# A change to a kernel

A Trainium2 kernel in raw Bass. Each change is traced through the code before it is run; then its result is given, and at the end why.

## The inputs

From the reference program:

~~~python
D_MODEL = 1024
BATCH = 1
SEQ = 1024
DEPTH = 1
GRID_W = 64
CTX_LEN = 256
MIX_W = D_MODEL
GDN_W = MIX_W // 2
GDN_DK = 128
GDN_DV = 128
GDN_HEADS = GDN_W // GDN_DV
SSM_W = MIX_W - GDN_W
SSM_HEADDIM = 64
SSM_HEADS = SSM_W // SSM_HEADDIM
SSM_GROUPS = 2
SSM_STATE = 128
SHORT_CONV = 3
CHUNK = 64
D_FF = ((8 * D_MODEL // 3 + 127) // 128) * 128
FFN_CONV = 3
EPS = 1e-6
GDN_SPLITS = (GDN_HEADS * GDN_DK, GDN_HEADS * GDN_DK, GDN_HEADS * GDN_DV, GDN_W, 2 * GDN_HEADS, 2 * GDN_HEADS)
SSM_SPLITS = (SSM_W, SSM_W, SSM_GROUPS * SSM_STATE, SSM_GROUPS * SSM_STATE, 2 * SSM_HEADS)
IN_DIM = sum(GDN_SPLITS) + sum(SSM_SPLITS)
GDN_CONV_CH = 2 * GDN_HEADS * GDN_DK + GDN_HEADS * GDN_DV
SSM_CONV_CH = SSM_W + 2 * SSM_GROUPS * SSM_STATE
D_RNN = 1024
RNN_BLOCKS = 8
RNN_BLOCK_W = D_RNN // RNN_BLOCKS
CONV_W = 4
LRU_C = 8.0
N_HEADS = 8
QK_NOPE = 128
QK_ROPE = 64
QK_DIM = QK_NOPE + QK_ROPE
V_DIM = 128
Q_LORA = 256
KV_LORA = 256
ROPE_THETA = 10000.0
Q_BLOCK = 128
def setup_inputs(seed=0):
    out = dict(first_inputs(seed))
    for name, value in second_inputs(seed + 1).items():
        if name != "x":
            out[name + "_2"] = value
    return out
def setup_inputs(seed=0):
    import zlib
    import numpy as np
    out = dict(_drawn_inputs(seed))
    spreads = {}
    factors = {'ctx': 3.374,
     'c_ctx': 3.836,
     'gdn_norm_g': 2.763,
     'ssm_conv_b': 3.003,
     'ssm_norm_g': 2.704,
     'ffn_conv_b': 3.46,
     'lru_ba_2': 64.0,
     'lru_bx_2': 38.251,
     'q_norm_g_2': 4.246,
     'kv_norm_g_2': 2.754,
     'qk_norm_q_g_2': 4.05,
     'qk_norm_k_g_2': 4.253,
     'router_bg_2': 18.594,
     'router_be_2': 15.554,
     'conv_b_2': 4.267}
    for name, (base, spread) in spreads.items():
        noise = np.random.default_rng([zlib.crc32(name.encode()), seed]).standard_normal(out[name].shape)
        drawn = base * np.exp(spread * noise) if base else spread * noise
        out[name] = jnp.asarray(drawn.astype(out[name].dtype))
    for name, factor in factors.items():
        out[name] = (out[name] * factor).astype(out[name].dtype)
    return out
~~~

## The kernel

This version passes the check below. Parts that the changes do not touch are left out, as marked.

~~~python
import numpy as np
from contextlib import ExitStack, contextmanager
import concourse.bass as bass
from concourse import mybir
from concourse.alu_op_type import AluOpType as ALU
F32 = mybir.dt.float32
I32 = mybir.dt.int32
U32 = mybir.dt.uint32
ACT = mybir.ActivationFunctionType
AX = mybir.AxisListType
P = 128
BANK = 512
D = 1024
KT = D // P
SEQ, CTX = 1024, 256
NX, NC = SEQ // P, CTX // P
NT = NX + NC
T = SEQ + CTX
# ... lines 19 to 26 left out
FT = DFF // P
GRID = 64
NH, NOPE, ROPE, DV = 8, 128, 64, 128
QK = NOPE + ROPE
LORA = 256
LT = LORA // P
# ... lines 33 to 71 left out
STAGE_NUMBERS = iter(range(1 << 30))
@contextmanager
def stage(nc, *names):
    number = next(STAGE_NUMBERS)
    sems = [nc.alloc_semaphore(f"{n}_s{number}") for n in names]
# ... lines 77 to 81 left out
    at = first
# ... lines 83 to 97 left out
def front(nc, S, io, x_stage, h, high, low, pj):
    GROUP, N_W, N_U, FIRST = BANK, 3, 3, 4
    with ExitStack() as ctx, stage(
# ... lines 101 to 103 left out
        rows_in, w_in = sems[:NT], sems[NT:NT + N_W]
# ... lines 105 to 247 left out
SLOTS = NT + NC
# ... lines 249 to 273 left out
        self.ws, self.ws_high, self.ws_low = [tile(f"ws_{n}", 32) for n in ("raw", "high", "low")]
        self.raw, self.high, self.low = [tile(f"first_{n}", P) for n in ("raw", "high", "low")]
def projections(nc, S, io, tri, high, low, pj):
    tiles = projection_tiles()
    MODS, M0 = 4 * KT, 2 * KT
    N, RING = len(tiles), 4
# ... lines 280 to 282 left out
    turned = [m for m, t in enumerate(tiles) if t.turns]
    stored = [m for m, t in enumerate(tiles) if t.feat is not None]
    convs = [m for m, t in enumerate(tiles) if t.conv is not None]
    with ExitStack() as ctx, stage(
# ... lines 287 to 290 left out
        w_in = sems[0:2]
        high_taken, w_split = sems[2:4]
        chunk_done, free = sems[4:7], sems[7:10]
        (convolved, activated, squared, summed, norms_taken, rooted, turn_done, turn_free) = sems[10:18]
        feat_out, tok_out = sems[18:22], sems[22:24]
        small_turned, small_taken, gates_in, act_done, gates_done, cols_full, cols_taken, cols_exp, rows_turned, rows_taken, record_done, gates_out, zeroed, mod_in0, mod_in1, c_in, c_ready, mod_used, chain = sems[24:]
# ... lines 297 to 300 left out
        parts = [(pj.high, pj.low), (tile("w_high1", [P, KT, P]), tile("w_low1", [P, KT, P]))]
# ... lines 302 to 304 left out
        raw, con = tile("raw", [P, 2, W2]), tile("con", [P, 2, W2])
        act_t = [tile(f"act{b}", [P, T]) for b in range(RING)]
        sq = tile("sq", [P, T])
# ... lines 308 to 685 left out
        self.S, self.H = tile(f"S{d}", GW), tile(f"H{d}", GW)
# ... lines 687 to 691 left out
def recurrences(nc, S, acc):
    names = DIRECTION_SEMS
    with ExitStack() as ctx, stage(nc, *[f"{n}_{d}" for d in range(2) for n in names], "chain", "zeroed",
                                *GATE_SEMS) as sems:
        sem = [DirectionSems(sems[d * len(names):(d + 1) * len(names)]) for d in range(2)]
        chain, zeroed = sems[2 * len(names):2 * len(names) + 2]
# ... lines 698 to 755 left out
        with nc.Block() as block:
# ... lines 757 to 969 left out
            def _(act):
# ... lines 971 to 978 left out
                def raw(s, d):
# ... lines 980 to 1314 left out
def rounded(ap):
    return ap.bitcast(mybir.dt.float32r)
def feature_tiles(w_dram):
    return w_dram.rearrange("(k p) m -> p k m", p=P)
class Source:
    def __init__(self, high, x, low):
        self.high, self.x, self.low = high, x, low
# ... lines 1322 to 1330 left out
def mix_out(nc, S, io, acc, mix, h, w_first, ff_parts, xT, spare, stream, ps_ff):
    FIRST = SEQ // (2 * P)
    with ExitStack() as ctx, stage(nc, "in0", "in1", "w_in0", "w_in1", "w_high_done", "w_split", "x_weighted", "y_gated", "o_gated", "summed",
# ... lines 1334 to 1341 left out
        loaded, w_in = [in0, in1], [w_in0, w_in1]
        tile = lambda n, shape: ctx.enter_context(nc.sbuf_tensor(n, shape, F32))
        w = w_first + [(tile(f"w_out_high{m}", [P, KT, P]), tile(f"w_out_low{m}", [P, KT, P])) for m in range(2, KT)]
        raw = [spare[:, 2 + b, :].rearrange("p (k c) -> p k c", c=P) for b in range(2)]
# ... lines 1346 to 1355 left out
        sq, y_rows = sqr, [y_row, acc_sq]
# ... lines 1357 to 1650 left out
IN2_X, IN2_Y, IN2_CQ, IN2_PE, IN2_GA, IN2_GB = 0, 1024, 2048, 2560, 2624, 3648
# ... lines 1652 to 1661 left out
def feed_forward(nc, S, io, parts, h, hidden, gu, xT, u, spare, stream, ps, tables, w_head, place):
    GATED, sets = 2 * FT, 4
    PARTS = [(0, 8), (8, 7), (15, 7)]
    N = GATED + len(PARTS) * KT
# ... lines 1666 to 1678 left out
    with ExitStack() as ctx, stage(nc, "w_in0", "w_in1", "high_taken", "w_split", "tile_done", "free0", "free1", "free2", "free3", "convolved", "activated", "zeroed", "slot_read", "hid_high", "hid_low", "x_in",
# ... lines 1680 to 1687 left out
        w_in, free = [w_in0, w_in1], [free0, free1, free2, free3]
# ... lines 1689 to 1691 left out
        raw = [as_weights(spare[:, 1 + b, :]) for b in range(2)]
# ... lines 1693 to 1702 left out
        lat, sq = spare, place
# ... lines 1704 to 1710 left out
        with nc.Block() as block:
            @block.sync
            def _(sp):
                for t in range(2, TOTAL):
                    if t >= 4:
                        sp.wait_ge(w_split, t - 3)
                    view, n = weights(t)
                    sp.dma_start(raw_of(t)[:, 0:n, :], view).then_inc(w_in[t % 2], 16)
                    if t == GATED:
                        sp.wait_ge(tile_done, GATED)
                        sp.dma_start(xT[:, :, :], stream).then_inc(x_in, 16)
                    if t == N + 2:
                        sp.wait_ge(tile_done, N)
                        sp.dma_start(ints, io["positions"][0, :].partition_broadcast(P)).then_inc(pos_in, 16)
                        sp.dma_start(w_head[:, :, :, :], io["w_head"][0]).then_inc(head_in, 16)
                sp.wait_ge(head_in, 16)
            @block.gpsimd
            def _(pool):
# ... lines 1729 to 1735 left out
                for t in range(2, TOTAL):
                    high, low = parts[t % 2]
                    n = weights(t)[1]
                    pool.wait_ge(w_in[t % 2], 16 * (t // 2))
                    pool.wait_ge(tile_done, t - 1)
                    nc.gpsimd.tensor_copy(rounded(high[:, 0:n, :]), raw_of(t)[:, 0:n, :]).then_inc(high_taken, 1)
                    pool.wait_ge(high_taken, t - 1)
                    nc.gpsimd.tensor_tensor(rounded(low[:, 0:n, :]), raw_of(t)[:, 0:n, :], high[:, 0:n, :], ALU.subtract).then_inc(w_split, 1)
                    if NORM + 3 <= t < NORM + 2 + KT:
                        collect(t - NORM - 2)
                pool.wait_ge(lat_squared, LT + 1)
                nc.gpsimd.tensor_tensor(sq[:, 1, :], sq[:, 1, :], sq[:, 2, :], ALU.add).then_inc(keys_joined, 1)
            @block.tensor
            def _(pe):
# ... lines 1750 to 1756 left out
                for t in range(N):
# ... lines 1758 to 1761 left out
                    if t >= 2:
                        pe.wait_ge(w_split, t - 1)
# ... lines 1764 to 1777 left out
                    last.then_inc(tile_done, 1)
                def token_sums():
                    wait_taken(pe, N - 1)
# ... lines 1781 to 1784 left out
                    last.then_inc(summed, 1)
# ... lines 1786 to 1790 left out
                def factor_spread():
                    pe.wait_ge(scaled, 1)
                    wait_taken(pe, N - 2)
# ... lines 1794 to 1809 left out
                def query_sums(m):
                    pe.wait_ge(lat_squared, LT + 2 + m)
# ... lines 1812 to 1819 left out
                for i in range(UN):
                    pe.wait_ge(w_split, N + i - 1)
                    if i < 2:
                        wait_taken(pe, N + i - sets)
# ... lines 1824 to 1840 left out
                    last.then_inc(tile_done, 1)
# ... lines 1842 to 1851 left out
            def _(act):
                def slots(part):
                    first, n = PARTS[part]
                    for k in range(n):
# ... lines 1856 to 1859 left out
                        else:
                            act.wait_ge(tile_done, LAST[part] + 1)
                        nc.scalar.activation(rounded(hidden.high[:, k, :]), gu[:, first + k, :], ACT.Copy).then_inc(hid_high, 1)
                act.wait_ge(zeroed, 1)
                for f in range(FT + 1):
# ... lines 1865 to 1867 left out
                    if f < FT:
                        act.wait_ge(tile_done, 2 * f + 1)
# ... lines 1870 to 1881 left out
                for m in range(KT):
                    wait_taken(act, NORM + m)
                    act.dma_start(stream[:, m, :], xT[:, m, :]).then_inc(x_out[m], 16)
                    if m >= 2:
                        act.wait_ge(collected, 2 * (m - 2) if m > 2 else 2)
                    nc.scalar.activation(squares[2 * (m % 2)], xT[:, m, :], ACT.Square).then_inc(squared, 1)
                    nc.scalar.activation(squares[2 * (m % 2) + 1], xT[:, m, :], ACT.Square, scale=S.vec[:, fg + m:fg + m + 1]).then_inc(squared, 1)
                    u_part(m)
                def latent(i):
                    act.wait_ge(tile_done, N + i + 1)
                    rows, out = ROPE if i == 0 else P, lat_ps[i % 2]
                    nc.scalar.activation(halves(sq[0:rows, i, :]), out[0:rows, :, :], ACT.Square).then_inc(lat_squared, 1)
# ... lines 1894 to 1906 left out
                nc.scalar.activation(rot[:, :], ang, ACT.Sin).then_inc(turned, 1)
# ... lines 1908 to 1913 left out
            def _(dve):
                link = Chain(dve, chain)
                ts, tt, stt = nc.vector.tensor_scalar, nc.vector.tensor_tensor, nc.vector.scalar_tensor_tensor
                def low(part):
                    first, n = PARTS[part]
                    for k in range(n):
                        dve.wait_ge(hid_high, slots_before[part] + k + 1)
                        tt(rounded(hidden.low[:, first + k, :]), gu[:, first + k, :], hidden.high[:, k, :], ALU.subtract).then_inc(hid_low, 1)
                nc.vector.memset(grid[:, :, :], 0.0).then_inc(zeroed, 1)
                for f in range(FT):
# ... lines 1924 to 1938 left out
                    dve.wait_ge(tile_done, 2 * f + 2)
# ... lines 1940 to 1943 left out
                def u_low_part(m):
                    dve.wait_ge(u_high, m + 1)
                    tt(rounded(u.low[:, m, :]), u.x[:, m, :], u.high[:, m, :], ALU.subtract).then_inc(u_low, 1)
                for t in range(GATED, N):
# ... lines 1948 to 1950 left out
                    dve.wait_ge(tile_done, t + 1)
# ... lines 1952 to 1955 left out
                    if t >= NORM:
                        wait_taken(dve, t)
                        ts(u.x[:, m, :], xT[:, m, :], both[:, m:m + 1], None, ALU.mult).then_inc(u_formed, 1)
# ... lines 1959 to 1967 left out
                dve.wait_ge(summed, 1)
                ts(den[:, 0, :], SUMS[:, 0:NX], 1.0 / D, EPS, ALU.mult, ALU.add)
                ts(st[:, 0, :], SUMS[:, 0:NX], 1.0 / D, EPS, ALU.mult, ALU.add).then_inc(mean_done, 1)
# ... lines 1971 to 1975 left out
                ts(st[:, 1, :], st[:, 1, :], 1.0 / D, EPS, ALU.mult, ALU.add).then_inc(mean_done, 1)
# ... lines 1977 to 1994 left out
                dve.wait_ge(turned, 1)
# ... lines 1996 to 2007 left out
                dve.wait_ge(lat_free, LT + 1)
                for m in range(LT):
                    tt(halves(lat[:, m, :]), halves(lat[:, m, :]), SPREAD[:, :, :], ALU.mult)
                dve.wait_ge(q_summed, LT)
                link(stt(den[:, 2, :], SUMS[:, 2 * NX:3 * NX], 1.0 / LORA, den[:, 0, :], ALU.mult, ALU.add))
                link(stt(den[:, 2, :], SUMS[:, 3 * NX:4 * NX], 1.0 / LORA, den[:, 2, :], ALU.mult, ALU.add))
                ts(tok[:, 0:NX], den[:, 2, :], EPS, None, ALU.mult)
HEAD_UNITS = [("k", 0), ("k", 1), ("q", 0), ("q", 1), ("q_rope", 0), ("q_rope", 1), ("keys", 0), ("keys", 1), ("v", 0), ("v", 1)]
UNITS_AT = {0: (0, 1), 1: (2, 3), 2: (4, 5), 3: (6, 7), 4: (8,), 5: (9,)}
SUMS_AT = {3: 0, 4: 4}
# ... lines 2018 to 2023 stand in the diff
    rot, kr, tok = tables.rot, tables.kr, tables.tok
# ... lines 2025 to 2044 stand in the diff
        tr, po, pj = bank("tr", 2), bank("po"), [bank(f"pj{b}") for b in range(2)]
        q_n, q_r, k_n, k_r = [lambda h, i=i: qk[:, h % 2, i, :] for i in range(4)]
        half = lambda c: slice(c * BANK, (c + 1) * BANK)
        with nc.Block() as block:
            @block.sync
            def _(sp):
                for h in range(1, NH):
# ... lines 2052 to 2057 stand in the diff
                    kind, c = HEAD_UNITS[j]
                    n = UPH * h + j
                    out, W = pj[n % 2], weights_of(h)
                    if j == 0 and h:
                        pe.wait_ge(w_in[h % 2], 16 * ((h + 1) // 2))
                    if n >= 2:
                        pe.wait_ge(free[n % 2], n // 2)
                    if kind in ("q", "q_rope", "k"):
                        i, first = {"q": (0, LT), "q_rope": (1, LT), "k": (2, 0)}[kind]
                        for m in range(LT):
                            last = nc.tensor.matmul(out[:, :], W[:, m, i, :], lat[:, first + m, half(c)], start=(m == 0), stop=(m == LT - 1))
                    elif kind == "v":
                        for t in range(4):
                            for m in range(LT):
                                at = (4 * c + t) * P
                                last = nc.tensor.matmul(out[:, t * P:(t + 1) * P], lat[:, m, at:at + P], W[:, m, 3, :],
# ... lines 2074 to 2077 left out
                    last.then_inc(unit_done, 1)
                def sums(h, first):
# ... lines 2080 to 2082 left out
                    if first:
                        last.then_inc(summed, 1)
                def scores(u):
# ... lines 2086 to 2089 left out
                    if u >= 2:
                        pe.wait_ge(exp_done, u - 1)
# ... lines 2092 to 2096 left out
                    if u == 0:
                        pe.wait_ge(mask_ready, 1)
                    nc.tensor.matmul(sc[u % 2][:, q_cols], rounded(one[:, :]), rounded(mask[:, :]), start=False, stop=True).then_inc(scores_done, 1)
                def turn(u):
                    pe.wait_ge(probs_done, u + 1)
                    if u >= 1:
                        pe.wait_ge(turned_out, u)
                    for t in range(units[u][1] + 1):
                        last = nc.tensor.transpose(tr[:, t * P:(t + 1) * P], p[u % 2][:, t * P:(t + 1) * P], S.ident)
                    last.then_inc(turned, 1)
                def values(u):
                    h, b = units[u]
                    pe.wait_ge(turned_out, u + 1)
                    if u >= 1:
                        pe.wait_ge(o_copied, u)
                    for t in range(b + 1):
                        last = nc.tensor.matmul(po[:, 0:P], v[h % 2][:, t, :], pT[u % 2][:, t * P:(t + 1) * P], start=(t == 0), stop=(t == b))
                    last.then_inc(pv_done, 1)
# ... lines 2115 to 2123 left out
                for u in range(U + 1):
# ... lines 2125 to 2128 left out
                    if following:
                        for j in UNITS_AT.get(at, ()):
                            head_unit(h + 1, j)
                        if at in SUMS_AT:
                            pe.wait_ge(o_copied, u - 1)
# ... lines 2134 to 2141 left out
            def _(act):
                def head_unit(h, j):
# ... lines 2144 to 2146 left out
                    if kind in ("q", "k"):
                        i, to, g = {"q": (0, q_n, "q_g_nope"), "k": (2, k_n, "k_g_nope")}[kind]
                        act.wait_ge(unit_done, n + 1)
# ... lines 2150 to 2157 left out
                    elif kind == "q_rope":
                        act.wait_ge(unit_done, n + 1)
                        nc.scalar.activation(sq[0:ROPE, 1, half(c)], src[0:ROPE, :], ACT.Square).then_inc(rope_squared, 1)
# ... lines 2161 to 2163 left out
                def root(h):
# ... lines 2165 to 2167 left out
                    nc.scalar.activation(sq[:, 2, :], sq[:, 2, :], ACT.Sqrt, scale=1.0 / QK).then_inc(rooted, 1)
                    act.wait_ge(sums_taken, h + 1)
                    nc.scalar.activation(norm[:, h % 2, :], norm[:, h % 2, :], ACT.Sqrt).then_inc(rooted, 1)
                def exponential(u):
                    h, b = units[u]
                    n = (b + 1) * P
                    act.wait_ge(max_done, u + 1)
                    if u >= 2:
                        act.wait_ge(turned, u - 1)
                    nc.scalar.activation(p[u % 2][:, 0:n], sc[u % 2][:, 0:n], ACT.Exp, bias=st[:, u % 2, 1:2],
                                         scale=norm[:, h % 2, b:b + 1], accum_out=st[:, u % 2, 2:3]).then_inc(exp_done, 1)
# ... lines 2179 to 2182 left out
                for u in range(U):
# ... lines 2184 to 2186 left out
                    for j in UNITS_AT.get(u % NX, ()) if h + 1 < NH else ():
                        head_unit(h + 1, j)
                    if u % NX == ROOT_AT and h + 1 < NH:
                        root(h + 1)
                    n = (b + 1) * P
                    act.wait_ge(turned, u + 1)
                    if u >= 2:
                        act.wait_ge(pv_done, u - 1)
                    nc.scalar.activation(pT[u % 2][:, 0:n], tr[:, 0:n], ACT.Copy).then_inc(turned_out, 1)
            @block.gpsimd
            def _(pool):
# ... lines 2198 to 2203 stand in the diff
                ts, tt, stt = nc.vector.tensor_scalar, nc.vector.tensor_tensor, nc.vector.scalar_tensor_tensor
                nc.vector.tensor_copy(rounded(one[:, :]), S.ident)
                nc.vector.tensor_copy(rounded(mask[:, :]), S.mat[:, MAT["neg1"], :]).then_inc(mask_ready, 1)
                def head_unit(h, j):
                    kind, c = HEAD_UNITS[j]
                    n = UPH * h + j
# ... lines 2210 to 2214 left out
                    elif kind == "v":
                        dve.wait_ge(unit_done, n + 1)
                        nc.vector.tensor_copy(v[h % 2][:, 4 * c:4 * c + 4, :].rearrange("p t c -> p (t c)"), src[:, :]).then_inc(done, 1)
                    elif kind == "keys":
                        dve.wait_ge(unit_done, n + 1)
                        tt(sq[:, 2, half(c)], src[:, :], tok_row[:, half(c)], ALU.add).then_inc(done, 1)
                def take_sums(h):
                    dve.wait_ge(summed, h + 1)
# ... lines 2223 to 2227 left out
                def divide_rotary(h):
                    tt(k_r(h), kr[:, :], sq[:, 2, :], ALU.mult).then_inc(head_ready, 1)
# ... lines 2230 to 2233 left out
                def maximum(u):
# ... lines 2235 to 2237 left out
                    stt(st[:, u % 2, 1:2], st[:, u % 2, 0:1], -1.0, norm[:, h % 2, b:b + 1], ALU.mult, ALU.mult).then_inc(max_done, 1)
# ... lines 2239 to 2248 left out
                for u in range(U + 1):
                    if u < U:
                        h, b = units[u]
                        n = (b + 1) * P
                        dve.wait_ge(exp_done, u + 1)
                        link(nc.vector.reciprocal(st[:, u % 2, 3:4], st[:, u % 2, 2:3]))
                        nc.vector.tensor_scalar(p[u % 2][:, 0:n], p[u % 2][:, 0:n], st[:, u % 2, 3:4], None, ALU.mult).then_inc(probs_done, 1)
                    if u + 1 < U:
                        maximum(u + 1)
                    if u % NX == 4 and u < U and h + 1 < NH:
                        take_sums(h + 1)
                    if u >= 1:
                        w_h, w_b = units[u - 1]
                        dve.wait_ge(pv_done, u)
                        nc.vector.tensor_copy(oT[:, w_h, w_b * P:(w_b + 1) * P], po[:, 0:P]).then_inc(o_copied, 1)
                    if u < U and h + 1 < NH:
                        for j in UNITS_AT.get(u % NX, ()):
                            head_unit(h + 1, j)
                        if u % NX == 5:
                            inverse(h + 1)
# ... lines 2269 to 2275 stand in the diff
    LAST_GATE = R + 2 * KT - 2
    def weights(t):
        if t < X:
            m, view = t // 2, (w_in2[:, :, IN2_GB:IN2_GB + D], feature_tiles(io["w_mla_o_2"]))[t % 2]
        elif t < Y:
            m, view = t - X, w_in2[:, :, IN2_X:IN2_X + D]
        elif t < R:
            m, view = t - Y, w_in2[:, :, IN2_Y:IN2_Y + D]
        elif t < W:
            m, view = (t - R) // 2, (w_in2[:, :, IN2_GA:IN2_GA + D], feature_tiles(io["w_rnn_o_2"]))[t % 2]
        else:
            m, view = t - W, feature_tiles(io["w_out_2"])
        return view[:, :, m * P:(m + 1) * P]
    def source(t):
        if t >= W:
            return merged_parts
        if t < X and t % 2:
            return o
        return xr_parts if R <= t and t % 2 else u
    with ExitStack() as ctx, stage(nc, "w_in0", "w_in1", "high_taken", "w_split", "tile_done", "free0", "free1", "o_high_done", "o_low_done",
                                   "lru_loaded", "lam_ready", "lam_exp", "lam_done", "gates_full",
                                   "sig_done", "exps_done", "mult_ready", "rooted", "scanned", "multiplied", "xr_high_done",
                                   "xr_low_done", "merged_done", "m_high_done", "m_low_done", "x_in", "spread", "router_in", "gw_ready",
                                   "x_done", "x_squared", "collected", "router_done", "expert_in", "half_done", "factor_in", "scaled", "gated", "chain") as (
            w_in0, w_in1, high_taken, w_split, tile_done, free0, free1, o_high_done, o_low_done, lru_loaded,
            lam_ready, lam_exp, lam_done, gates_full, sig_done, exps_done, mult_ready, rooted, scanned, multiplied, xr_high_done,
            xr_low_done, merged_done, m_high_done, m_low_done, x_in, spread, router_in, gw_ready, x_done, x_squared, collected, router_done, expert_in, half_done, factor_in, scaled, gated, chain):
# ... lines 2303 to 2310 stand in the diff
        ps = [ctx.enter_context(nc.psum_tensor(f"ps_br{b}", [P, 2, BANK], F32)) for b in range(2)]
        ps_lru = ctx.enter_context(nc.psum_tensor("ps_lru", [P, 2, 2 * BANK], F32))
        r, g, a, e2 = [lambda b, i=i: temps[:, 4 * b + i, :] for i in range(4)]
        row = [spare[:, 0, :], spare[:, 3, :]]
        squares, acc_sq = [temps[:, KT - 2 + b, :] for b in range(2)], xr[:, KT - 2, :]
        logits = ps_lru[:, 1, :].rearrange("p (n c) -> p n c", c=P)[:, :, 0:NG + NE]
# ... lines 2317 to 2319 left out
        whole = lambda ap: ap.rearrange("p a c -> p (a c)")
        lam0, ba, bx = VEC["lru_lambda_2"][0], VEC["lru_ba_2"][0], VEC["lru_bx_2"][0]
        cw, cb = VEC["conv_w_2"][0], VEC["conv_b_2"][0]
        lam = S.vec[:, lam0:lam0 + KT]
        flat = lambda n: lam_t[n][:, :]
# ... lines 2325 to 2333 stand in the diff
                    if t == X + 1:
                        wait_taken(sp, X - 1)
                        for j, n in enumerate(("lru_wa_2", "lru_wx_2")):
                            sp.dma_start(w_lru[j], io[n].rearrange("n k j -> k n j")).then_inc(lru_loaded, 16)
                    if t == W:
                        sp.wait_ge(tile_done, LAST_GATE + 1)
                        sp.dma_start(xT[:, :, :], stream).then_inc(x_in, 16)
                    if t == W + 1:
                        sp.wait_ge(tile_done, W)
                        sp.dma_start(first_experts[0][:, :], io["exp_w"][0:P, :]).then_inc(expert_in, 16)
                        sp.dma_start(routing[:, :], io["routing"]).then_inc(expert_in, 16)
                    if t == W + 3:
                        sp.dma_start(first_experts[1][:, :], io["exp_w"][STATIC * P:(STATIC + 1) * P, :]).then_inc(expert_in, 16)
                sp.wait_ge(expert_in, 48)
            @block.gpsimd
            def _(pool):
                def collect(m):
                    pool.wait_ge(x_squared, m + 1)
# ... lines 2352 to 2364 stand in the diff
                collect(KT - 2)
            @block.tensor
            def _(pe):
                def gates(n):
                    wait_taken(pe, X + n)
# ... lines 2370 to 2373 left out
                    for j in range(2):
                        for c in range(2):
                            last = nc.tensor.matmul(ps_lru[:, j, c * BANK:(c + 1) * BANK], w_lru[j][:, n, :],
                                                    xr[:, n, c * BANK:(c + 1) * BANK], start=True, stop=True)
                    last.then_inc(gates_full, 1)
                def sums(sq, tiles):
# ... lines 2380 to 2383 left out
                def router(m, tiles):
                    for n in tiles:
                        nc.tensor.matmul(logits[:, n, :], xT[:, m, n * P:(n + 1) * P], gw[:, m, :],
# ... lines 2387 to 2395 left out
                low_done = {G + 1: o_low_done, R + 1: xr_low_done, W: m_low_done}
                for t in range(N):
                    if t == W - 1:
                        pe.wait_ge(sig_done, KT)
                        for n in range(NX):
# ... lines 2401 to 2408 stand in the diff
                    def part(c, k, j):
                        w, x = factors[j]
                        return nc.tensor.matmul(ps[t % 2][:, c, :], rounded(w[:, k, :]), rounded(x[:, k, c * BANK:(c + 1) * BANK]),
                                                start=(k == 0 and j == 0), stop=(k == KT - 1 and j == 2))
                    if t < N - 1:
# ... lines 2414 to 2427 left out
                    last.then_inc(tile_done, 1)
# ... lines 2429 to 2440 left out
            def _(act):
# ... lines 2442 to 2459 left out
                def xr_high(m):
                    act.wait_ge(multiplied, m + 1)
                    nc.scalar.activation(rounded(xr_parts.high[:, m, :]), xr[:, m, :], ACT.Copy).then_inc(xr_high_done, 1)
# ... lines 2463 to 2465 left out
                nc.scalar.activation(factor[:, :], tables.factor[:, :], ACT.Copy).then_inc(factor_in, 1)
# ... lines 2467 to 2480 left out
                act.wait_ge(tile_done, LAST_GATE + 1)
                for m in range(KT):
                    act.wait_ge(merged_done, m + 1)
                    nc.scalar.activation(rounded(merged_parts.high[:, m, :]), merged[:, m, :], ACT.Copy).then_inc(m_high_done, 1)
                for m in range(KT - 1):
# ... lines 2486 to 2488 left out
                    nc.scalar.activation(acc_sq if m == 0 else squares[m % 2], xT[:, m, :], ACT.Square).then_inc(x_squared, 1)
                act.wait_ge(collected, KT - 3)
                for c in range(2):
                    at = slice(c * BANK, (c + 1) * BANK)
                    act.wait_ge(x_done, KT + c)
                    nc.scalar.activation(squares[(KT - 1) % 2][:, at], xT[:, KT - 1, at], ACT.Square).then_inc(x_squared, 1)
                nc.scalar.activation(flat("e")[:, 0:1], S.ones[:, 0:1], ACT.Sqrt)
            @block.vector
            def _(dve):
                tt, stt, ts = nc.vector.tensor_tensor, nc.vector.scalar_tensor_tensor, nc.vector.tensor_scalar
                link = Chain(dve, chain)
                def scale(t, to):
                    dve.wait_ge(tile_done, t + 1)
# ... lines 2502 to 2504 left out
                def convolve(m):
                    dve.wait_ge(tile_done, X + m + 1)
# ... lines 2507 to 2515 left out
                def unit(n):
# ... lines 2517 to 2523 left out
                    nc.vector.tensor_tensor_scan(xr[:, n, :], a(b), g(b), 0.0, ALU.mult, ALU.add).then_inc(scanned, 1)
                link(ts(flat("m"), lam, -1.0, 0.0, ALU.mult, ALU.max))
                stt(flat("e"), flat("m"), -2.0, lam, ALU.mult, ALU.subtract).then_inc(lam_ready, 1)
# ... lines 2527 to 2534 left out
                tt(gw[:, :, :], gw[:, :, :], over(S.vec[:, g0:g0 + KT], [P, KT, NG + NE]), ALU.mult).then_inc(gw_ready, 1)
                low_parts(nc, dve, o, o_high_done, o_low_done)
                dve.wait_ge(factor_in, 1)
                for m in range(KT):
                    scale(G + 2 * m, row[m % 2])
                    dve.wait_ge(gated, m + 1)
                    dve.wait_ge(tile_done, G + 2 * m + 2)
                    tt(halves(merged[:, m, :]), halves(row[m % 2]), ps[1][:, :, :], ALU.mult).then_inc(free[1], 1)
# ... lines 2543 to 2547 left out
                for m in range(KT):
# ... lines 2549 to 2551 left out
                    tt(xr[:, m, :], xr[:, m, :], row[m % 2], ALU.mult).then_inc(multiplied, 1)
                    if m >= 1:
                        dve.wait_ge(xr_high_done, m)
                        tt(rounded(xr_parts.low[:, m - 1, :]), xr[:, m - 1, :], xr_parts.high[:, m - 1, :], ALU.subtract).then_inc(xr_low_done, 1)
                dve.wait_ge(xr_high_done, KT)
                tt(rounded(xr_parts.low[:, KT - 1, :]), xr[:, KT - 1, :], xr_parts.high[:, KT - 1, :], ALU.subtract).then_inc(xr_low_done, 1)
                def merged_low(m):
                    dve.wait_ge(m_high_done, m + 1)
                    tt(rounded(merged_parts.low[:, m, :]), merged[:, m, :], merged_parts.high[:, m, :], ALU.subtract).then_inc(m_low_done, 1)
                for m in range(KT):
# ... lines 2562 to 2566 left out
                    dve.wait_ge(tile_done, R + 2 * m + 2)
                    tt(halves(row[m % 2]), halves(row[m % 2]), ps[1][:, :, :], ALU.mult).then_inc(free[1], 1)
                    wait_taken(dve, R + 2 * m + 1)
                    tt(merged[:, m, :], merged[:, m, :], row[m % 2], ALU.add).then_inc(merged_done, 1)
# ... lines 2571 to 2574 left out
                for m in range(KT):
                    link(stt(xT[:, m, :], xT[:, m, :], S.vec[:, fg + m:fg + m + 1], ps_lru[:, 0, :], ALU.mult, ALU.mult))
                    if m == KT - 1:
                        for c in range(2):
# ... lines 2579 to 2581 left out
                            else:
                                dve.wait_ge(tile_done, N)
                            tt(xT[:, m, at], xT[:, m, at], ps[m % 2][:, c, :], ALU.add).then_inc(x_done, 1)
                        break
                    dve.wait_ge(tile_done, W + m + 1)
# ... lines 2587 to 2606 left out
def experts(nc, S, io, xT, spare, w, routing, offset):
# ... lines 2608 to 2615 left out
    with ExitStack() as ctx, stage(
            nc, *[f"w13_in{n}" for n in range(6)], *[f"w2_in{n}" for n in range(6)], *[f"late_in{n}" for n in range(3)],
            *[f"x_in{n}" for n in range(3)], "y_out0", "y_out1", *[f"h_stored{t}" for t in range(NX)],
            *[f"tile_in{t}" for t in range(NX)], "turned", "rooted", "inverted", "scaled", "h_ready", "diff_ready", "exp_done", "counted", "chain", "hot_ready", "blocks_ready", "marks_ready", "spots_ready",
            "root_split", "shares_ready", "shares_done", "share_ready", "rounded_ready", "u_chain", "placed", "chosen", "ranked", "table_done", "tok_found", "tok_spread", "tok_ready", "table_ready", "over_ready", "over_done", "over_share_ready", "over_found", "over_spread", "over_tok_ready", "weights_ready", "x_taken",
            "xT_ready", "h_done", "s_ready", "g_ready", "g_turned", "gT_ready", "y_done", "y_ready", "added", "out_stored") as sems:
        w13_in, w2_in, late_in, x_in, y_out = sems[0:6], sems[6:12], sems[12:15], sems[15:18], sems[18:20]
        h_stored, tile_in = sems[20:28], sems[28:36]
        (turned, rooted, inverted, scaled, h_ready, diff_ready, exp_done, counted, chain, hot_ready, blocks_ready, marks_ready, spots_ready,
         root_split, shares_ready, shares_done, share_ready, rounded_ready, u_chain, placed, chosen, ranked, table_done, tok_found, tok_spread, tok_ready, table_ready, over_ready, over_done, over_share_ready, over_found, over_spread, over_tok_ready, weights_ready, x_taken,
         xT_ready, h_done, s_ready, g_ready, g_turned, gT_ready, y_done, y_ready, added, out_stored) = sems[36:]
        at = lambda n, shape, where, dt=F32: nc.alloc_sbuf_tensor_at(f"mo_{n}", shape, dt, offset=where)
        low, middle, top_place = offset["oT"] + UNIT * 4, offset["uT"] + 2 * UNIT * 4, offset["o_high"] + UNIT * 4
# ... lines 2629 to 2661 left out
        rank, whole, past, first, high = [tile(n, [P, 2 * NX]) for n in ("rank", "whole", "past", "first", "high")]
# ... lines 2663 to 2700 left out
        with nc.Block() as block:
            @block.sync
            def _(sp):
# ... lines 2704 to 2719 left out
                sp.wait_ge(turned, NX)
# ... lines 2721 to 2738 left out
                for t in range(NX):
                    for n in range(2):
                        sp.dma_start(y_back(t)[:, n * D:(n + 1) * D],
                                     S.y_dram[n * SEQ + t * P:n * SEQ + (t + 1) * P, :]).then_inc(tile_in[t], 16)
# ... lines 2743 to 2747 left out
            def _(pool):
                gtt, gts = nc.gpsimd.tensor_tensor, nc.gpsimd.tensor_scalar
                link = Chain(pool, u_chain)
                nc.gpsimd.tensor_copy(rounded(under_tri[:, :]), S.mat[:, MAT["before"], :]).then_inc(rounded_ready, 1)
# ... lines 2752 to 2782 left out
                def gather(b):
                    n = rank_of(b)
                    for c in range(QUARTERS):
                        rows = over_tok[:, c, n:n + 1] if is_late(b) else tok[:, c, n:n + 1]
                        nc.gpsimd.indirect_dma_start(
                            out=x[b % 3][:, c * SEGMENT:(c + 1) * SEGMENT], out_offset=None, in_=h_quarters, in_offset=bass.IndirectOffsetOnAxis(
                                ap=rows, axis=0), bounds_check=QUARTERS * SEQ - 1, oob_is_err=False).then_inc(x_in[b % 3], 16)
                def scatter(b):
                    n = rank_of(b)
                    rows = over_table[:, n:n + 1] if is_late(b) else table[:, n:n + 1]
                    nc.gpsimd.indirect_dma_start(
                        out=S.y_dram, out_offset=bass.IndirectOffsetOnAxis(ap=rows, axis=0), in_=y[b % 2],
                        in_offset=None, bounds_check=2 * SEQ - 1, oob_is_err=False).then_inc(y_out[b % 2], 16)
# ... lines 2796 to 2814 left out
            def _(pe):
# ... lines 2816 to 2826 left out
                for t in range(NX):
# ... lines 2828 to 2833 left out
                    last.then_inc(turned, 1)
# ... lines 2835 to 2899 left out
            def _(act):
                nc.scalar.activation(rinv[:, :], mean_square, ACT.Sqrt).then_inc(rooted, 1)
                for t in range(NX):
                    act.wait_ge(turned, t + 1)
# ... lines 2904 to 2910 left out
                nc.scalar.activation(prob[:, 1, :], prob[:, 1, :], ACT.Exp).then_inc(exp_done, 1)
# ... lines 2912 to 2933 left out
            def _(dve):
# ... lines 2935 to 3051 left out
                dve.wait_ge(exp_done, 1)
# ... lines 3053 to 3070 left out
                for t in range(NX):
                    dve.wait_ge(tile_in[t], 48)
                    link(stt(h_back(t), y_back(t)[:, 0:D], gates[:, t:t + 1], h_back(t), ALU.mult, ALU.add))
                    stt(h_back(t), y_back(t)[:, D:2 * D], gates[:, NX + t:NX + t + 1], h_back(t), ALU.mult, ALU.add).then_inc(added, 1)
def build_program(nc, io):
    with ExitStack() as ctx:
        dram = lambda n, shape: nc.dram_tensor(n, shape, F32, kind="Internal").ap()
        tile = lambda n, shape, dt=F32: ctx.enter_context(nc.sbuf_tensor(n, shape, dt))
        S = Shared()
        S.mat, S.vec, S.row = tile("mat", [P, NMAT, P]), tile("vec", [P, NVEC]), tile("row", [P, NROW])
        lvl_at = nc.sbuf_base
        S.lvl = tile("lvl", [P, 2 * LEVELS + 1, SP])
        S.mod, S.fac, S.first_norm = tile("mod", [P, 2, 48]), tile("fac", [P, 3, KT]), tile("first_norm", [P, NX])
        S.query_eps = S.mod[:, 1, 2 * KT:6 * KT].rearrange("p (t h) -> p t h", h=GH)
        S.xT_dram = dram("xT_scratch", (P, KT, SEQ))
        S.z_dram = dram("z_scratch", (P, 2 * GH, SEQ))
        S.feat_dram = dram("feat_scratch", (P, N_FEAT, SLOTS * P))
        S.tok_dram = dram("tok_scratch", (P, N_TOK, SLOTS * P))
        S.small_dram = dram("small_scratch", (P, SLOTS, 2, NSMALL))
        S.rows_dram = dram("rows_scratch", (24, SLOTS * P))
        S.xn_dram = dram("xn_scratch", (SEQ, D))
        S.h_dram = dram("h_scratch", (SEQ, D))
        S.y_dram = dram("y_scratch", (2 * SEQ, D))
        S.ident, S.ones = S.mat[:, MAT["ident"], :], S.mat[:, MAT["ones"], :]
# ... lines 3095 to 3106 left out
        stream = S.xT_dram
        bytes_of = lambda kt: kt * SEQ * 4
        offset = {}
# ... lines 3110 to 3114 left out
        def source(n, high, x, place, kt=KT):
            at = lambda part, where, kt: nc.alloc_sbuf_tensor_at(f"{n}_{part}", [P, kt, SEQ], F32, offset=offset[where])
            return Source(at("high", high, KT), x, at("low", place, kt))
# ... lines 3118 to 3120 left out
        xT, spare = acc[:, 0:KT, :], acc[:, KT:SLOTS, :]
        with features("ffn_high"), ExitStack() as banks:
            place = nc.alloc_sbuf_tensor_at("ff_parts", [P, 4, KT, P], F32, offset=offset["ffn_high"] + bytes_of(KT + FT))
            ff_parts = [(place[:, 2 * b, :, :], place[:, 2 * b + 1, :, :]) for b in range(2)]
            h = source("ffn_in", "ffn_high", xT, "stream")
            ps_ff = [banks.enter_context(nc.psum_tensor(f"ps_ff{b}", [P, 2, BANK], F32)) for b in range(4)]
            with features("mixT"):
                mix = source("mix", "ffn_high", None, "mixT")
                mix_out(nc, S, io, acc, mix, h, ff_parts, ff_parts, xT, spare, stream, ps_ff)
            with features("guT", FT) as guT, nc.sbuf_tensor("ff_parts_place", [P, 4, KT, P], F32):
                at = lambda n, shape, where: nc.alloc_sbuf_tensor_at(n, shape, F32, offset=where)
                uT = at("uT_features", [P, KT, SEQ], offset["guT"])
                u = source("u", "stream", uT, "guT")
                tables = Tables(at, offset["guT"] + bytes_of(KT))
                w_head = at("first_head", [P, LT, 4, P], offset["ffn_high"] + bytes_of(5))
                feed_forward(nc, S, io, ff_parts, h, source("hidden", "ffn_high", guT, "guT", FT), guT, xT, u, spare, stream, ps_ff,
                             tables, w_head, at("ff_place", [P, KT, SEQ], offset["ffn_high"]))
        with features("oT") as oT, features("uT"):
            at = lambda n, where: nc.alloc_sbuf_tensor_at(n, [P, UNIT], F32, offset=where)
# ... lines 3140 to 3153 stand in the diff
        experts(nc, S, io, xT, spare, [[w[2 * q], w[2 * q + 1]] for q in range(3)], routing, offset)
def _columns(a):
    return a.reshape(-1, P).T
def _constants():
    i, j = np.arange(P)[:, None], np.arange(P)[None, :]
# ... lines 3159 to 3177 left out
def _layout(a):
# ... lines 3179 to 3192 left out
    for n, to in (("qk_norm_q_g_2", "q_g"), ("qk_norm_k_g_2", "k_g")):
# ... lines 3194 to 3201 left out
    for n, (at, w) in VEC.items():
# ... lines 3203 to 3206 left out
    for n, (at, w) in ROW.items():
        rows[0, at:at + w] = row[n]
    w_in = f("w_in")
# ... lines 3210 to 3216 left out
    w_in_2, w_uq, w_ukv = f("w_in_2"), f("w_uq_2"), f("w_ukv_2")
# ... lines 3218 to 3245 left out
    io = {n[3:-5]: nc.dram_tensor(n, v.shape, mybir.dt.from_np(v.dtype), kind="ExternalInput").ap()
          for n, v in arrays.items()}
# ... lines 3248 to 3251 left out
~~~

## The check

Each version is built for the chip and then run in the instruction-level simulator with its race detector on. The run must end, and the outputs must be finite and agree with the reference within bounds. A version can fail by a data race, a semaphore race, a deadlock, NaN or inf, wrong values, a read of memory that it has not written, or a refusal by the build. The simulator fills memory that was never written with NaN and refuses most reads of bytes that still belong to an earlier tile.

## Change 1, to the kernel above

~~~diff
--- before.py
+++ after.py
@@ -2018,6 +2018,14 @@
 ROOT_AT = 4
 VALUES = HEAD_UNITS.index(("v", 0))
 BLOCK_ORDER = [7, 0, 6, 1, 5, 2, 4, 3]
+def branch_raw(spare):
+    return [spare[:, 1 + b, :].rearrange("p (k c) -> p k c", c=P) for b in range(2)]
+def branch_parts(nc, at):
+    number = next(STAGE_NUMBERS)
+    place = lambda n, b, i: nc.alloc_sbuf_tensor_at(f"{n}{b}_{number}", [P, KT, P], F32, offset=at + (2 * b + i) * D * 4)
+    return [(place("w_br_high", b, 0), place("w_br_low", b, 1)) for b in range(2)]
+def branch_first(io, t):
+    return (feature_tiles(io["w_in_2"])[:, :, IN2_GB:IN2_GB + P], feature_tiles(io["w_mla_o_2"])[:, :, 0:P])[t]
 def mla_heads(nc, S, io, lat, tables, qk, oT, w_head):
     scale, UPH = float(QK) ** -0.5, len(HEAD_UNITS)
     units = [(h, b) for h in range(NH) for b in BLOCK_ORDER]
@@ -2025,20 +2033,23 @@
     U = len(units)
     with ExitStack() as ctx, stage(
             nc, "w_in0", "w_in1", "unit_done", "free0", "free1", "rope_squared", "squared", "joined", "summed", "sums_taken", "rooted", "tok_spread", "head_ready", "scores_done",
-            "max_done", "exp_done", "probs_done", "turned", "turned_out", "pv_done", "o_copied", "mask_ready", "chain") as sems:
+            "max_done", "exp_done", "probs_done", "turned", "turned_out", "pv_done", "o_copied", "mask_ready", "next_in0", "next_in1", "next_high", "next_split", "chain") as sems:
         w_in, free = sems[0:2], sems[3:5]
         unit_done = sems[2]
         (rope_squared, squared, joined, summed, sums_taken, rooted, tok_spread, head_ready, scores_done, max_done, exp_done, probs_done, turned, turned_out,
-         pv_done, o_copied, mask_ready, chain) = sems[5:]
+         pv_done, o_copied, mask_ready, next_in0, next_in1, next_high, next_split, chain) = sems[5:]
+        next_in, raw = [next_in0, next_in1], branch_raw(lat)
         tile = lambda n, shape: ctx.enter_context(nc.sbuf_tensor(f"mh_{n}", shape, F32))
         bank = lambda n, banks=1: ctx.enter_context(nc.psum_tensor(f"mh_{n}", [P, banks * BANK], F32))
-        w = [tile(f"w{b}", [P, LT, 4, P]) for b in range(2)]
         weights_of = lambda h: w_head if h == 0 else w[h % 2]
         tok_row = oT[:, NH - 1, :]
         v = [tile(f"v{b}", [P, NX, DV]) for b in range(2)]
-        sq = tile("sq", [P, 3, SEQ])
         p = [tile("p_large", [P, SEQ]), tile("p_small", [P, BANK])]
         pT = [tile("pT_large", [P, SEQ]), tile("pT_small", [P, BANK])]
+        parts_at = nc.sbuf_base
+        w = [tile(f"w{b}", [P, LT, 4, P]) for b in range(2)]
+        sq = tile("sq", [P, 3, SEQ])
+        parts = branch_parts(nc, parts_at)
         st, norm = tile("st", [P, 2, 4]), tile("norm", [P, 2, NX])
         one, mask = tile("one", [P, P]), tile("mask", [P, P])
         sc = [bank("sc_large", 2), bank("sc_small")]
@@ -2052,6 +2063,9 @@
                     if h >= 3:
                         sp.wait_ge(unit_done, UPH * (h - 1))
                     sp.dma_start(w[h % 2][:, :, :, :], io["w_head"][h]).then_inc(w_in[h % 2], 16)
+                sp.wait_ge(unit_done, UPH * NH)
+                for t in range(2):
+                    sp.dma_start(raw[t][:, :, :], branch_first(io, t)).then_inc(next_in[t], 16)
             @block.tensor
             def _(pe):
                 def head_unit(h, j):
@@ -2198,6 +2212,14 @@
                 for h in range(NH):
                     pool.wait_ge(squared, 3 * (h + 1))
                     nc.gpsimd.tensor_tensor(sq[0:ROPE, 0, :], sq[0:ROPE, 0, :], sq[0:ROPE, 1, :], ALU.add).then_inc(joined, 1)
+                pool.wait_ge(unit_done, UPH * NH)
+                pool.wait_ge(summed, NH)
+                for t, (high, low) in enumerate(parts):
+                    pool.wait_ge(next_in[t], 16)
+                    nc.gpsimd.tensor_copy(rounded(high[:, :, :]), raw[t][:, :, :]).then_inc(next_high, 1)
+                    pool.wait_ge(next_high, t + 1)
+                    nc.gpsimd.tensor_tensor(rounded(low[:, :, :]), raw[t][:, :, :], high[:, :, :], ALU.subtract).then_inc(next_split, 1)
+                pool.wait_ge(next_split, 2)
             @block.vector
             def _(dve):
                 link = Chain(dve, chain)
@@ -2269,7 +2291,8 @@
                             divide_keys(h + 1)
                         elif u % NX == 6:
                             divide_rotary(h + 1)
-def branch(nc, S, io, u, o, merged, merged_parts, xr, xr_parts, temps, xT, spare, stream, first_experts, routing, tables, gw):
+    return parts_at
+def branch(nc, S, io, u, o, merged, merged_parts, xr, xr_parts, temps, xT, spare, stream, first_experts, routing, tables, gw, parts_at):
     w_in2 = feature_tiles(io["w_in_2"])
     G, X, Y, R, W = 0, 2 * KT, 3 * KT, 4 * KT, 6 * KT
     N = 7 * KT
@@ -2303,8 +2326,8 @@
         w_in, free = [w_in0, w_in1], [free0, free1]
         wait_taken = lambda eng, t: eng.wait_ge(free[t % 2], t // 2 + 1)
         tile = lambda n, shape: ctx.enter_context(nc.sbuf_tensor(n, shape, F32))
-        raw = [spare[:, 1 + b, :].rearrange("p (k c) -> p k c", c=P) for b in range(2)]
-        parts = [(tile(f"w_br_high{b}", [P, KT, P]), tile(f"w_br_low{b}", [P, KT, P])) for b in range(2)]
+        raw, parts = branch_raw(spare), branch_parts(nc, parts_at)
+        tile("w_br_place", [P, (parts_at + 4 * D * 4 - nc.sbuf_base) // 4])
         lam_t = {n: tile(f"lam_{n}", [P, KT]) for n in ("e", "m", "q", "z", "z2", "p")}
         fac = tile("lam_fac", [P, 3, KT])
         factor = tile("row_factor", [P, SEQ])
@@ -2325,9 +2348,9 @@
         with nc.Block() as block:
             @block.sync
             def _(sp):
-                for t in range(N):
-                    if t >= 2:
-                        sp.wait_ge(w_split, t - 1)
+                for t in range(2, N):
+                    if t >= 4:
+                        sp.wait_ge(w_split, t - 3)
                     sp.dma_start(raw[t % 2][:, :, :], weights(t)).then_inc(w_in[t % 2], 16)
                     if t == 2:
                         sp.dma_start(gw[:, :, :], io["router_w"].rearrange("(k p) m -> p k m", p=P)).then_inc(router_in, 16)
@@ -2352,13 +2375,12 @@
                     if m >= 2:
                         pool.wait_ge(collected, m - 1)
                     nc.gpsimd.tensor_tensor(acc_sq, acc_sq, squares[m % 2], ALU.add).then_inc(collected, 1)
-                for t in range(N):
+                for t in range(2, N):
                     high, low = parts[t % 2]
-                    pool.wait_ge(w_in[t % 2], 16 * (t // 2 + 1))
-                    if t >= 2:
-                        pool.wait_ge(tile_done, t - 1)
+                    pool.wait_ge(w_in[t % 2], 16 * (t // 2))
+                    pool.wait_ge(tile_done, t - 1)
                     nc.gpsimd.tensor_copy(rounded(high[:, :, :]), raw[t % 2][:, :, :]).then_inc(high_taken, 1)
-                    pool.wait_ge(high_taken, t + 1)
+                    pool.wait_ge(high_taken, t - 1)
                     nc.gpsimd.tensor_tensor(rounded(low[:, :, :]), raw[t % 2][:, :, :], high[:, :, :], ALU.subtract).then_inc(w_split, 1)
                     if t > W + 2:
                         collect(t - W - 2)
@@ -2401,8 +2423,8 @@
                             last = nc.tensor.matmul(ps_lru[:, 0, n * P:(n + 1) * P], S.first_norm[:, n:n + 1].to_broadcast([P, P]), S.ident,
                                                     start=True, stop=True)
                         last.then_inc(spread, 1)
-                    pe.wait_ge(w_split, t + 1)
                     if t >= 2:
+                        pe.wait_ge(w_split, t - 1)
                         wait_taken(pe, t - 2)
                     (w_high, w_low), src = parts[t % 2], source(t)
                     factors = ((w_high, src.high), (w_high, src.low), (w_low, src.high))
@@ -3140,14 +3162,14 @@
             w = {0: at("mo_w00", offset["oT"])}
             with nc.sbuf_tensor("tables_place", [P, 3 * SEQ + 2 * NX], F32):
                 with nc.sbuf_tensor("qk", [P, 2, 4, SEQ], F32) as qk:
-                    mla_heads(nc, S, io, spare, tables, qk, oT, w_head)
+                    parts_at = mla_heads(nc, S, io, spare, tables, qk, oT, w_head)
             with features("merged") as merged:
                 with features("o_high") as temps:
                     w[1] = at("mo_w01", offset["o_high"])
                     routing = nc.alloc_sbuf_tensor_at("routing", [P, NROUTING], F32, offset=ROUTING_AT)
                     gw = nc.alloc_sbuf_tensor_at("router_gw", [P, KT, NG + NE], F32, offset=lvl_at)
                     branch(nc, S, io, u, source("o", "o_high", oT, "oT"), merged, source("merged", "uT", merged, "merged"), oT,
-                           source("xr", "o_high", oT, "oT"), temps, xT, spare, stream, [w[0], w[1]], routing, tables, gw)
+                           source("xr", "o_high", oT, "oT"), temps, xT, spare, stream, [w[0], w[1]], routing, tables, gw, parts_at)
         for n in range(2):
             w[2 + n] = at(f"mo_w1{n}", offset["uT"] + n * UNIT * 4)
             w[4 + n] = at(f"mo_w2{n}", offset["stream"] + n * UNIT * 4)
~~~

### Trace

1. The hunks, in order.
 - New helpers: `branch_raw` (slots 1 and 2 of `spare`), `branch_parts` (four `[P, KT, P]` tensors from a given address) and `branch_first` (weight views 0 and 1).
 - `mla_heads` semaphores: adds `next_in0`, `next_in1`, `next_high`, `next_split`.
 - `mla_heads` tiles: `w` and `sq` move behind `v`, `p`, `pT`; `parts_at` is taken in front of them.
 - `mla_heads` sync: two DMAs after `unit_done` reaches `UPH * NH`.
 - `mla_heads` gpsimd: splits the two weight tiles.
 - `branch` signature takes `parts_at`; `raw` and `parts` come from the helpers, with a `w_br_place` reservation.
 - `branch` sync, gpsimd and tensor loops start their weight work at t = 2, with new counts.
 - `build_program` passes `parts_at` on.

2. Bytes under the new parts. One `w` tile is 2*4*128*4 = 4096 B and `sq` is 3*4096 = 12288 B. Relative to `parts_at`, w[0] is 0..4096, w[1] 4096..8192, sq[0] 8192..12288, sq[1] 12288..16384 and sq[2] 16384..20480. `branch_parts` uses offsets (2b+i)*4096, so high0 lies on w[0], low0 on w[1], high1 on sq[0] and low1 on sq[1]. sq[2] stays outside.

3. Can Pool overwrite w[0] or w[1] while heads still need them? `UPH` is 10, so the wait is `unit_done >= 80`. Each `head_unit` on TensorE increments once, 8 heads by 10 units, so 80 comes with the completion of head 7's last unit, after every matmul that reads `W`. The Trainium skill's TensorE page says matmuls complete in program order. The last `w` DMA (h = 7) was awaited by PE at its j == 0. Both tiles are dead by then.

4. Can sq[0] or sq[1] still be in use? The squares feed `sums`, which increments `summed` only when `first` is nonzero: `SUMS_AT = {3: 0, 4: 4}` gives one increment per head, the one after the second half. `take_sums` waits `summed, h + 1`, which agrees. Pool waits `summed, NH` = 8, so head 7's sums are done. Pool's own join of sq[0] and sq[1] precedes those sums. The ACT squares precede them too, through `squared` and `unit_done` dependencies.

5. After unit 80, DVE may still run `inverse(7)`, `divide_keys(7)` and `divide_rotary(7)`, and ACT `root(7)`. The printed lines use `sq[:, 2, :]`: the Sqrt in `root`, the ADD in "keys", and `tt(k_r(h), kr[:, :], sq[:, 2, :], ALU.mult)`. That is 16384..20480, disjoint from low1. The bodies of `inverse` and `divide_keys` are left out; nothing printed puts them on sq[0] or sq[1].

6. The raw landing zone is `lat[:, 1, :]` and `lat[:, 2, :]`, holding latent slots. The printed readers of `lat` are the matmuls in "q", "k", "q_rope" (`lat[:, first + m, ...]`) and "v" (slots 0 and 1). All of them are head units. SP waits `unit_done, UPH * NH` before issuing, which closes this.

7. The split itself, t = 0: DMA gives next_in0 = 16, Pool waits 16, copies high0, waits `next_high, 1`, subtracts into low0. For t = 1: next_in1 = 16, `next_high` 2, and `next_split` ends at 2. Each in-flight DMA has its own semaphore, counted to the full 16. Copy and subtract run on Pool from SBUF to SBUF, with the same dtypes and forms as the loop in `branch`. The last line `pool.wait_ge(next_split, 2)` orders the completion before the block ends.

8. Does SP or Pool wait for something depending on them? PE's units of head 7 need `w_in`, `free` and `joined`. SP issued all w DMAs before its new wait, and Pool finished all eight joins before its own. No cycle appears.

9. Contents. `weights(0)` is w_in2 columns IN2_GB..IN2_GB+P and `weights(1)` is w_mla_o_2 columns 0..P. `branch_first` returns exactly those, in that order.

10. Do parts survive into `branch`? Let B be the base before `tables_place`. That tile is (3*1024+16)*4 = 12352 B, qk is 2*4*1024*4 = 32768 B, v 8192 B, p 6144 B, pT 6144 B. The sum is 65600, so parts_at = B + 65600 if nothing is padded. In `branch`, `merged` and `temps` take 2*32768 = 65536, so the base is B + 65536. Parts begin 64 B above the end of `temps`. `w_br_place` is (65600+16384-65536)/4 = 4112 floats, ending at B + 81984, exactly the end of low1. The lam tiles and `row_factor` follow after that. `o.high` and `xr.high` lie in `o_high`, the lows in `oT`, `merged` or `uT`; none touches the parts.

11. Is reading through freshly named handles a problem? The second `branch_parts` call draws a new stage number, so the names differ while offsets and shape are equal. The bytes are physical and were written as float32r values. The passing code already reads `w_head` and `ff_parts` after other tiles are reserved on top of their addresses. A builder check bound to the tensor name rather than the address would object, but no printed line shows one.

12. Space. `mla_heads` holds the same tiles in another order; the parts fit within the 20480 B of w and sq. `branch` grows by 64 B. A full total cannot be formed, since NMAT, NVEC and NROW are not printed. `ROUTING_AT` is not printed either.

13. SP in `branch`: t = 2 and 3 issue without a wait into raw[0] and raw[1], whose last readers were Pool's split in the previous block, closed by `next_split`. t = 4 waits `w_split >= 1`, the split of t = 2. t = 55 waits 52, the split of t = 53. Correct for a ring of two. The `gw` DMA at t == 2 now starts earlier, into `lvl_at`; formerly it waited only for a weight split, which protected nothing at that address.

14. Pool in `branch`: t = 2 waits `w_in[0] >= 16`, t = 3 `w_in[1] >= 16`, t = 4 `w_in[0] >= 32`, t = 55 `w_in[1] >= 432`, being 27 DMAs on odd tiles 3..55. The counts match. `tile_done, t - 1` means tile t-2 has been multiplied, including tiles 0 and 1 from the pre-split parts. `high_taken, t - 1` is 1 at t = 2 and 54 at t = 55, matching.

15. PE: t = 0 and 1 do not wait for a split; those parts come from the earlier block. t = 2 waits `w_split >= 1`, t = 55 waits 54, the number of splits made. For t = 1 the source is `o`, guarded by `o_low_done` in `low_done` at G + 1; the high wait stands in left-out lines. The removed `w_split` wait never covered `o`. No other printed line reads `w_split` or `high_taken` in `branch`.

16. Weighing. No fault was found in counts, lifetimes or addresses. The riskiest access is Pool's write of high1 and low1 onto sq[0] and sq[1] while head 7's attention runs; `pool.wait_ge(summed, NH)` together with `unit_done, UPH * NH` closes it. What remains is a left-out use of these rows, or a fixed address or space limit met by 64 more bytes. The forecast is a pass.

Verdict before the run: it passes the check (chance of passing: 83 in 100).

### Result

The version read memory that it had not written, or went out of bounds.

~~~text
RuntimeError: Attempt to read data for sbuf tensor w_br_high0_9_20192 (id: 193) accessed memory that's potentially conflicting with
  - w_br_high0_7_17043 (line 2025, 
~~~

## Trying a fix

The message, cut after "line 2025,", refuses a read through `w_br_high0_9_20192` because its bytes may conflict with `w_br_high0_7_17043`. Line 2025 is the `place` lambda of `branch_parts`. `mla_heads` calls it and Pool fills that set of four tensors; `branch` calls it again with the same `parts_at`. The new set has the same offsets but was never written, and TensorE reads it at t = 0. Step 11 raised this doubt but took physical bytes as enough. Its precedents `w_head` and `ff_parts` each pass one handle on. The second `branch_parts(nc, parts_at)` set off the fault. A repair must carry the written tensors into `branch`, highs and lows of both tiles alike, while `w_br_place` still needs `parts_at`. Returning both from `mla_heads` does that without another split; `raw` is already a view of one tensor.

~~~diff
--- before.py
+++ after.py
@@ -2292,6 +2292,6 @@
                         elif u % NX == 6:
                             divide_rotary(h + 1)
-    return parts_at
-def branch(nc, S, io, u, o, merged, merged_parts, xr, xr_parts, temps, xT, spare, stream, first_experts, routing, tables, gw, parts_at):
+    return parts_at, parts
+def branch(nc, S, io, u, o, merged, merged_parts, xr, xr_parts, temps, xT, spare, stream, first_experts, routing, tables, gw, parts_at, parts):
     w_in2 = feature_tiles(io["w_in_2"])
     G, X, Y, R, W = 0, 2 * KT, 3 * KT, 4 * KT, 6 * KT
@@ -2327,5 +2327,5 @@
         wait_taken = lambda eng, t: eng.wait_ge(free[t % 2], t // 2 + 1)
         tile = lambda n, shape: ctx.enter_context(nc.sbuf_tensor(n, shape, F32))
-        raw, parts = branch_raw(spare), branch_parts(nc, parts_at)
+        raw = branch_raw(spare)
         tile("w_br_place", [P, (parts_at + 4 * D * 4 - nc.sbuf_base) // 4])
         lam_t = {n: tile(f"lam_{n}", [P, KT]) for n in ("e", "m", "q", "z", "z2", "p")}
@@ -3163,5 +3163,5 @@
             with nc.sbuf_tensor("tables_place", [P, 3 * SEQ + 2 * NX], F32):
                 with nc.sbuf_tensor("qk", [P, 2, 4, SEQ], F32) as qk:
-                    parts_at = mla_heads(nc, S, io, spare, tables, qk, oT, w_head)
+                    parts_at, parts = mla_heads(nc, S, io, spare, tables, qk, oT, w_head)
             with features("merged") as merged:
                 with features("o_high") as temps:
@@ -3170,5 +3170,5 @@
                     gw = nc.alloc_sbuf_tensor_at("router_gw", [P, KT, NG + NE], F32, offset=lvl_at)
                     branch(nc, S, io, u, source("o", "o_high", oT, "oT"), merged, source("merged", "uT", merged, "merged"), oT,
-                           source("xr", "o_high", oT, "oT"), temps, xT, spare, stream, [w[0], w[1]], routing, tables, gw, parts_at)
+                           source("xr", "o_high", oT, "oT"), temps, xT, spare, stream, [w[0], w[1]], routing, tables, gw, parts_at, parts)
         for n in range(2):
             w[2 + n] = at(f"mo_w1{n}", offset["uT"] + n * UNIT * 4)
~~~

TensorE at t = 0 and 1 now reads the same four tensors that Pool wrote in `mla_heads`, so no second owner of the bytes exists; later splits write them too. `w_br_place` still reserves the range and nothing touches it. Addresses and counts do not change. The remaining risk is a fault further on in `branch` that the stopped run never reached, such as a left-out wait that leaned on the removed split waits. A pass is likely. Chance of passing: 88 in 100.

The patched version passed the check.

The check accepts one set of handles for writer and reader, and no later fault showed. The patch changes no instruction, address or wait: both sets of handles name the same bytes, so it only quiets the check. The patched version was not run on a chip. It adds no wait and gives up no part of the change. One statement is too wide: "no second owner of the bytes exists" holds only for the reads and writes of the parts. The tiles `w` and `sq` held the same bytes earlier in `mla_heads`, and `w_br_place` reserves them in `branch`, though nothing reads or writes through it.

## Why change 1 failed

The rule comes from the check's own text: the simulator refuses most reads of bytes that still belong to an earlier tile. Equal offset, shape and dtype do not pass ownership from one handle to another.

Before the change, `branch` reserved its parts itself, Pool's loop began at t = 0 and wrote them, and TensorE waited `w_split, t + 1` before each tile, so writer and reader shared handles.

By the code, `next_split` orders the two early splits before the block ends and the bytes are the right ones, so this fault alone would not harm a chip run (not run).

On a chip. Only the checker objects to this; by the code and the pages no harm to the result on a chip follows (not run).

The trace in hindsight. Step 11 reached the spot and closed it wrongly. It said that a check bound to the tensor name would object "but no printed line shows one". The statement of the check does show one. Asking who writes `w_br_high0` under the second name before TensorE's t = 0 gives nobody.

A reservation laid over the addresses of `w_head` or `ff_parts` is not a second handle used for reading, so that precedent covered `w_br_place` and not the second `branch_parts` call.

Step 16 built its forecast of a pass on this: it ranked the write onto `sq` as the riskiest access, though its waits close it, and left the second set of handles out of the risks that remain. The byte sums in step 10 and the semaphore counts in steps 13 to 15 hold on recount, so the addresses matched and only the ownership failed.

To carry over. When a change carries SBUF data from one stage to the next, check that the reader uses the handle that the writer used, or a view of it; most reads through a fresh `alloc_sbuf_tensor_at` at the same offset are refused by this simulator while the bytes still belong to the earlier handle.
